# A change to a kernel

A Trainium2 kernel in Tile. Each change is traced through the code before it is run; then its result is given, and at the end why.

## The inputs

From the reference program:

~~~python
D_MODEL = 1024
BATCH = 1
SEQ = 512
DEPTH = 1
D_MIX = D_MODEL
D_SSM = D_MIX // 2
SSM_GROUP = 16
N_SSM_GROUPS = D_SSM // SSM_GROUP
SSM_STATE = 64
D_ATTN = D_MIX - D_SSM
HEAD_DIM = 64
N_HEADS = D_ATTN // HEAD_DIM
N_KV_HEADS = 2
KV_REP = N_HEADS // N_KV_HEADS
D_KV = N_KV_HEADS * HEAD_DIM
D_IN = D_SSM + D_ATTN + 2 * D_KV
WINDOW = 128
BLOCK = WINDOW
ROPE_THETA = 500000.0
ROPE_DIM = HEAD_DIM // 4
D_FF = ((8 * D_MODEL // 3 + 255) // 256) * 256
RES_HALF = 0.5
EPS = 1e-6
NEG_INF = -1e30
DT_MIN = 1e-3
DT_MAX = 1e-1
kernel_name = "hymba_s5_swa_sink_macaron"
F32 = jnp.float32
~~~

The reference program's inputs, by name, type and shape:

~~~text
x: float32 [1, 512, 1024]
ffn1_norm: float32 [1, 1024]
ffn1_w_gate: float32 [1, 1024, 2816]
ffn1_w_up: float32 [1, 1024, 2816]
ffn1_w_down: float32 [1, 2816, 1024]
mix_norm: float32 [1, 1024]
w_in: float32 [1, 1024, 1280]
ssm_A_re: float32 [1, 32, 64]
ssm_A_im: float32 [1, 32, 64]
ssm_log_dt: float32 [1, 32]
ssm_B_re: float32 [1, 32, 64, 16]
ssm_B_im: float32 [1, 32, 64, 16]
ssm_C_re: float32 [1, 32, 16, 64]
ssm_C_im: float32 [1, 32, 16, 64]
ssm_D: float32 [1, 512]
ssm_w_glu: float32 [1, 512, 512]
ssm_b_glu: float32 [1, 512]
attn_sinks: float32 [1, 8]
ssm_out_norm: float32 [1, 512]
attn_out_norm: float32 [1, 512]
w_out: float32 [1, 1024, 1024]
ffn2_norm: float32 [1, 1024]
ffn2_w_gate: float32 [1, 1024, 2816]
ffn2_w_up: float32 [1, 1024, 2816]
ffn2_w_down: float32 [1, 2816, 1024]
final_norm: float32 [1024]
~~~

## The kernel

This version passes the check below. Parts that the changes do not touch are left out, as marked.

~~~python
from contextlib import ExitStack
import numpy as np
import concourse.bacc as bacc
import concourse.bass as bass
import concourse.tile as tile
from concourse import mybir
from concourse.bass_utils import run_bass_kernel_spmd
F32 = mybir.dt.float32
F32R = mybir.dt.float32r
I32 = mybir.dt.int32
AF = mybir.ActivationFunctionType
ALU = mybir.AluOpType
AX = mybir.AxisListType
P = 128
D = 1024
L = 512
KT = D // P
DFF = 2816
NF = DFF // P
NG = 32
NP = NG // 2
SC = 16
T = 8
NCH = L // T
NH = 8
HD = 64
HALF = 8
EPS = 1e-6
FGROUPS = {1: ((0, 6), (6, 12), (12, 17), (17, 22)), 2: ((0, 6), (6, 12), (12, 18), (18, 22))}
HEADS = [0, 1, 4, 5, 2, 3, 6, 7]
# ... lines 31 to 36 stand in the diff
         "S4 S0 Q3 E4 S5 S1 S2 E0 E1 S3 E2 T0 Z1 E5 E3 S6 E6 T1 G0 G1 T2 T5 G2 V0 G3 N0 T3 S7 E7 T4 V1 T6 O0 "
         "D0 V2 T7 D1 D2 D3 V3 W0 M0 O1 W1 O2 W2 M1 O3 W3 X0 W4 N1 w2 W5 w0 X1 X2 X3 X4 W6 x0 w1 x1 w4 w3 w5 "
         "X5 X6 x2 w6 W7 x3 X7 x4 w7 x5 x6 x7")
ENGINES = ("higlu1=G hiout00=G loglu1=G loout00=G lowq3=G pt01=V pt11=V pt20=A pt21=V pt30=A pt31=V pt41=V "
         "pt51=V ql1=G ql3=G ro00=G ro02=G ro10=G ro11=V rope83=G s0000=G s0001=G s0010=G s0100=G s0101=G "
         "s1011=G s1111=G y001=A y011=A yh000=V yh100=V yh101=V yh111=V yl000=G yl010=G yl110=G zi0=V zr0=V "
         "zr1=V")
PIO2 = [float.fromhex("0x1.92p+0"), float.fromhex("0x1.fb4p-12"), float.fromhex("0x1.4442d18469899p-24")]
def lay_out(inp):
    g = {n: np.asarray(a, dtype=a.dtype) for n, a in inp.items()}
    c = np.ascontiguousarray
    out = {}
    out["xT"] = c(g["x"].reshape(L, D).T.reshape(KT, P, L))
    def wtiles(w):
        k, m = w.shape
        return w.reshape(k // P, P, m // P, P).transpose(2, 1, 0, 3)
    for i in (1, 2):
        gt = wtiles(g[f"ffn{i}_w_gate"][0])
# ... lines 55 to 60 stand in the diff
    out["gfin"] = c(np.tile(g["final_norm"][None, :], (P, 1)))
    w_in = g["w_in"][0]
    out["wu"] = c(wtiles(w_in[:, :512]))
    wq = w_in[:, 512:1024].reshape(D, 2, 4, HD).transpose(0, 2, 1, 3).reshape(D, 512)
    out["wq"] = c(wq.reshape(4, 2, P, 512).transpose(0, 2, 1, 3))
    out["wkv"] = c(w_in[:, 1024:].reshape(2, 4, P, 256).transpose(0, 2, 1, 3))
    out["wglu"] = c(wtiles(g["ssm_w_glu"][0]).reshape(2, 2, P, 4, P).transpose(0, 2, 1, 3, 4).reshape(2, P, 8, P))
    wo = wtiles(g["w_out"][0]).reshape(4, 2, P, 2, 4, P)
    out["wout"] = c(wo.transpose(3, 0, 2, 1, 4, 5).reshape(2, 4, P, 8, P))
    def cols(v):
        return v.reshape(-1, P).T
# ... lines 72 to 79 left out
    def pairs(a):
        return a.reshape(NP, 2 * 64, SC).transpose(1, 0, 2).reshape(P, NP * SC)
# ... lines 82 to 84 left out
    out["sC"] = c(np.stack([np.concatenate([cre, cim]).reshape(P, 512),
                            np.concatenate([cim, cre]).reshape(P, 512)], axis=1))
    cbd = np.zeros((2, 2, 64, NP, 2, SC), np.float32)
# ... lines 88 to 90 left out
    out["sCbd"] = c(cbd.reshape(2, P, 512).transpose(1, 0, 2))
    dp = np.zeros((P, NG, SC), np.float32)
    dd = g["ssm_D"][0].reshape(NG, SC)
    for ch in range(SC):
        dp[112 + ch, :, ch] = dd[:, ch]
    out["sD"] = c(dp.reshape(P, 512))
    inv = np.float32(500000.0) ** (-np.arange(HALF, dtype=np.float32) * np.float32(2.0) / np.float32(16.0))
    ang = np.arange(L, dtype=np.float32)[:, None] * inv.astype(np.float32)[None, :]
    cs, sn = np.cos(ang.astype(np.float64)), np.sin(ang.astype(np.float64))
    tab = np.concatenate([cs, cs, -sn, sn], axis=1).astype(np.float32)
    tab = tab.reshape(4, P, 32).transpose(1, 0, 2).reshape(P, 128)
# ... lines 102 to 106 left out
    out["cst"] = c(np.concatenate([np.eye(P), np.ones((P, P)), tab, mask, sgn], axis=1).astype(np.float32))
    return out
class Body:
    def __init__(self, ctx, tc, d, out):
        self.tc, self.nc, self.d, self.out = tc, tc.nc, d, out
        self.small = []
        self.engines = dict(kv.split("=") for kv in ENGINES.split())
# ... lines 114 to 120 stand in the diff
        nc = self.nc
        return {"V": nc.vector, "G": nc.gpsimd, "A": nc.scalar}[self.engines.get(key, default)]
    def copy(self, key, out, x, default="A"):
        e = self.eng(key, default)
        (e.copy if e is self.nc.scalar else e.tensor_copy)(out, x)
    def m2(self, dt=F32, name="m2"):
        return self.m2p.tile([P, 512], dt, name=name, tag="m2")
    def ps(self, name="ps"):
        return self.pp.tile([P, 512], F32, name=name, tag="ps")
    def tiny(self, n, name, dt=F32):
        return self.tp.tile([P, n], dt, name=name)
    def weight_tiles(self):
        return (self.wp.tile([P, 1024], F32, name="wraw"), self.wp.tile([P, 1024], F32R, name="whi"),
                self.wp.tile([P, 1024], F32R, name="wlo"))
    def weight_part(self, tiles, src, c0, c1, key=""):
        raw, hi, lo = (t[:, c0:c1] for t in tiles)
        self.nc.sync.dma_start(raw, src[:, c0:c1])
        self.copy("hi" + key, hi, raw)
        self.eng("lo" + key).tensor_tensor(lo, raw, hi.bitcast(F32), op=ALU.subtract)
    def weight(self, src, cols, key=""):
# ... lines 141 to 151 stand in the diff
        while self.small:
            self.small.pop(0)()
    def split_gain(self, x, g):
        nc = self.nc
        hi = self.m2(F32R, "hi")
        nc.scalar.activation(hi, x, AF.Copy, scale=g)
        lo = self.m2(F32R, "lo")
        nc.vector.scalar_tensor_tensor(lo, x, g, hi.bitcast(F32), op0=ALU.mult, op1=ALU.subtract)
        return hi, lo
    def split(self, x):
        nc = self.nc
        hi = self.m2(F32R, "hi")
        nc.scalar.copy(hi, x)
        lo = self.m2(F32R, "lo")
        nc.vector.tensor_tensor(lo, x, hi.bitcast(F32), op=ALU.subtract)
        return hi, lo
    def rsqrt(self, v, n):
# ... lines 169 to 171 left out
        for i in range(3):
# ... lines 173 to 176 left out
            z = self.tiny(n, "rs_y") if i < 2 else self.tp.tile([P, n], F32, name="rs_o", bufs=4)
# ... lines 178 to 180 left out
    def rstd_tok(self, pieces, dim, done):
        nc = self.nc
        pr = self.ps("pr")
        def mm(tt, i):
            nc.tensor.matmul(pr[:, tt:tt + 1], pieces[i][:, tt * P:(tt + 1) * P], self.ones[:, 0:1],
                             start=(i == 0), stop=(i == len(pieces) - 1))
        def last():
            v = self.tiny(4, "rs_v")
            nc.vector.tensor_scalar(v, pr[:, 0:4], 1.0 / dim, EPS, op0=ALU.mult, op1=ALU.add)
            done(self.rsqrt(v, 4))
        for tt in range(4):
            for i in range(len(pieces)):
                self.small.append(lambda tt=tt, i=i: mm(tt, i))
        self.small.append(last)
    def rstd_bcast(self, rtok):
        nc = self.nc
        hi, lo = self.tiny(4, "rb_h", F32R), self.tiny(4, "rb_l", F32R)
        nc.vector.tensor_copy(hi, rtok)
        nc.vector.tensor_tensor(lo, rtok, hi.bitcast(F32), op=ALU.subtract)
        pr = self.ps("prb")
        for n, r in enumerate((hi, lo)):
# ... lines 202 to 206 left out
            nc.tensor.matmul(pr, self.ones_r, dg, start=(n == 0), stop=(n == 1))
        r = self.m2(name="R")
        nc.scalar.copy(r, pr)
# ... lines 210 to 214 left out
        def add(self, x, last=False):
            b = self.b
            sq = b.m2(name="sq")
            b.nc.scalar.activation(sq, x, AF.Square)
            if self.acc is None:
                self.acc = sq
            else:
                b.nc.gpsimd.tensor_tensor(self.acc, self.acc, sq, op=ALU.add)
            if last:
                self.pieces = [self.acc]
    def consts(self):
        nc = self.nc
        self.cst = self.cp.tile([P, 641], F32, name="cst")
        self.gains = self.cp.tile([P, 52], F32, name="gains")
# ... lines 229 to 235 left out
        self.g_ffn1, self.g_mix, self.g_ffn2, self.g_fin = (gs[:, i * 8:i * 8 + 8] for i in range(4))
        self.g_ssm, self.g_attn, self.b_glu = (gs[:, 32 + i * 4:36 + i * 4] for i in range(3))
        self.sinks = gs[:, 44:52]
    def start(self):
        nc = self.nc
        self.prenorm(self.g_ffn1)
        self.x = [self.cp.tile([P, 512], F32, name=f"x{k}") for k in range(KT)]
        src = self.d["wgu1"][0]
        ws = [self.weight_tiles() for _ in range(2)]
        cuts = {0: (0, 2), 2: (2, 5), 5: (5, 8)}
        for k in range(KT):
            nc.sync.dma_start(self.x[k], self.d["xT"][k])
            if k in cuts:
                for gu in range(2):
                    self.weight_part(ws[gu], src[gu].rearrange("p k m -> p (k m)"), cuts[k][0] * P, cuts[k][1] * P)
            self.xg.append(self.split_gain(self.x[k], self.g_ffn1[:, k:k + 1]))
        self.first = [(w[1], w[2]) for w in ws]
    def first_norm(self):
        self.nc.sync.dma_start(self.cst, self.d["cst"])
        self.ones_r = self.cp.tile([P, P], F32R, name="ones_r")
        self.nc.vector.tensor_copy(self.ones_r, self.ones)
        for k in range(KT):
            self.ss.add(self.x[k], last=(k == KT - 1))
        self.norm_tok()
    def warm_up(self):
# ... lines 261 to 263 left out
        nc.scalar.activation(self.tiny(1, "warm"), z[:, 0:1], AF.Silu)
        ps = self.ps("warm")
        for _ in range(8):
            nc.tensor.matmul(ps, z[:, 0:P], z, start=True, stop=True)
    def prenorm(self, g):
        self.xg = []
        self.ss = self.SumSq(self)
        self.next_gain = g
    def prenorm_tile(self, m):
        g = self.next_gain
        if g is not None:
            self.xg.append(self.split_gain(self.x[m], g[:, m:m + 1]))
        self.ss.add(self.x[m], last=(m == KT - 1))
    def norm_tok(self):
        self.rstd_tok(self.ss.pieces, D, lambda r: setattr(self, "rtok", r))
    def norm_bcast(self):
        self.drain()
        self.R = self.rstd_bcast(self.rtok)
    def activate(self, pg, pu):
        nc = self.nc
        g = self.m2(name="g")
        nc.vector.tensor_tensor(g, pg, self.R, op=ALU.mult)
        s = self.m2(name="s")
        nc.scalar.activation(s, g, AF.Silu)
        u = self.m2(name="u")
        nc.vector.tensor_tensor(u, pu, self.R, op=ALU.mult)
        a = self.m2(name="a")
        nc.vector.tensor_tensor(a, s, u, op=ALU.mult)
        return self.split(a)
    def first_pair(self, i, wgu, xg):
        if i == 1:
            ws = self.first
            cuts = [(k, k + 1) for k in range(KT)]
        else:
            ws = [self.weight(wgu[0, gu].rearrange("p k m -> p (k m)"), 1024) for gu in range(2)]
            cuts = [(0, KT - 1), (KT - 1, KT)]
        pair = [self.ps("gu") for _ in range(2)]
        for k0, k1 in cuts:
            if i == 2 and k1 == KT:
                self.norm_tok()
            for (wh, wl), ps in zip(ws, pair):
                for k in range(k0, k1):
                    self.mm3(ps, wh[:, k * P:(k + 1) * P], wl[:, k * P:(k + 1) * P], xg[k][0], xg[k][1],
                             k == 0, k == KT - 1)
        return pair
    def ffn(self, i, next_gain, extra):
        nc = self.nc
        xg = self.xg
        wgu, wd = self.d[f"wgu{i}"], self.d[f"wd{i}"]
        def background():
# ... lines 314 to 320 stand in the diff
            pend = []
            for f in range(f0, f1):
                if f == 0:
                    pend.append(self.first_pair(i, wgu, xg))
                    continue
                pair = []
                for gu in range(2):
                    wh, wl = self.weight(wgu[f, gu].rearrange("p k m -> p (k m)"), 1024)
                    ps = self.ps("gu")
                    for k in range(KT):
                        self.mm3(ps, wh[:, k * P:(k + 1) * P], wl[:, k * P:(k + 1) * P], xg[k][0], xg[k][1],
                                 k == 0, k == KT - 1)
                    pair.append(ps)
                    hook = hooks.get((f, gu))
                    if hook:
                        hook()
                    else:
                        background()
                pend.append(pair)
                while pend and f >= ready:
# ... lines 341 to 348 stand in the diff
                wh, wl = self.weight(wd[m, :, f0:f1].rearrange("p k m -> p (k m)"), nf * P)
                ps = self.ps("dn")
                for j in range(nf):
                    self.mm3(ps, wh[:, j * P:(j + 1) * P], wl[:, j * P:(j + 1) * P], acts[j][0], acts[j][1],
                             j == 0, j == nf - 1)
                nc.vector.scalar_tensor_tensor(self.x[m], ps, 0.5, self.x[m], op0=ALU.mult, op1=ALU.add)
                if last:
                    self.prenorm_tile(m)
                else:
# ... lines 358 to 363 stand in the diff
        steps = []
        def step(f):
            steps.append(f)
            return f
        S = self
        def tt(out, a, b, op, eng=None):
            (eng or V).tensor_tensor(out, a, b, op=op)
# ... lines 371 to 386 left out
        def rint(out, a, scale):
            t = self.tiny(NG, "s_rint")
            ts(t, a, scale, ALU.mult, RND, ALU.add)
            ts(out, t, RND, ALU.subtract)
        def poly(out, r, cs, first):
            p = self.tiny(NG, "s_pl")
            ts(p, r, cs[0], ALU.mult)
            for cc in cs[1:]:
# ... lines 395 to 398 left out
        def exp(out, x):
# ... lines 400 to 412 left out
            tt(k2, k, k1, ALU.subtract)
# ... lines 414 to 419 left out
        prm = cp.tile([P, 3 * NG], F32, name="s_prm")
        are, aim, ldt = (prm[:, i * NG:(i + 1) * NG] for i in range(3))
        ar, ai, er, cs_, sn_, zr, zi = (cp.tile([P, NG], F32, name=f"s_{n}")
                                        for n in ("ar", "ai", "er", "c", "s", "zr", "zi"))
        @step
        def _():
# ... lines 426 to 434 left out
        def _():
# ... lines 436 to 444 left out
            for i, (v, c) in enumerate(((k, -c1), (K, -4096 * c2), (k, -c2), (K, -4096 * c3), (k, -c3))):
# ... lines 446 to 448 left out
            q = t32("q4")
# ... lines 450 to 466 left out
            tt(cs_, a, b, ALU.subtract)
# ... lines 468 to 474 left out
        def _():
# ... lines 476 to 482 left out
            for o, s1, s2, op in ((zr, nr, ai, ALU.add), (zi, ai, nr, ALU.subtract)):
# ... lines 484 to 488 left out
        pr = {n: cp.tile([P, NP], F32, name=f"p_{n}") for n in ("ar", "ai", "er", "c", "s", "zr", "zi")}
        @step
        def _():
            for n, src in (("ar", ar), ("ai", ai), ("er", er), ("c", cs_), ("s", sn_), ("zr", zr), ("zi", zi)):
                v = src.rearrange("p (q g) -> p q g", g=2)
                for g2 in range(2):
                    V.tensor_copy(pr[n][g2 * 64:g2 * 64 + 64], v[g2 * 64:g2 * 64 + 64, :, g2])
        def big(name):
            return cp.tile([P, 4096], F32, name=name, tag="big", bufs=2)
        S.big = big
        aB = big("aB").rearrange("p (r q s c) -> p r q s c", r=2, q=NP, s=T)
        def bc(v, n):
            k = v.shape[1]
            return v.rearrange("p (q o) -> p q o", o=1).broadcast_to([P, k, n])
        def half(t, i):
            return t[:, i * 256:(i + 1) * 256].rearrange("p (q c) -> p q c", q=NP)
        @step
        def _():
            sb = S.m2(name="sB")
            nc.sync.dma_start(sb, d["sB"])
            bre, bim = half(sb, 0), half(sb, 1)
            zrb, zib = bc(pr["zr"], SC), bc(pr["zi"], SC)
            t = S.m2(name="tB")
            t2 = S.m2(name="tB2")
            tt(half(t, 0), bre, zrb, ALU.mult, G)
            tt(half(t, 1), bim, zib, ALU.mult, G)
            tt(aB[:, 0, :, 7], half(t, 0), half(t, 1), ALU.subtract, G)
            tt(half(t2, 0), bim, zrb, ALU.mult, G)
            tt(half(t2, 1), bre, zib, ALU.mult, G)
            tt(aB[:, 1, :, 7], half(t2, 0), half(t2, 1), ALU.add, G)
        def chain_b(s):
            def f():
                arb, aib = bc(pr["ar"], SC), bc(pr["ai"], SC)
                x, y = aB[:, 0, :, s + 1], aB[:, 1, :, s + 1]
                t = S.m2(name="tB")
                t2 = S.m2(name="tB2")
                tt(half(t, 0), x, arb, ALU.mult, G)
                tt(half(t, 1), y, aib, ALU.mult, G)
                tt(aB[:, 0, :, s], half(t, 0), half(t, 1), ALU.subtract, G)
                tt(half(t2, 0), y, arb, ALU.mult, G)
                tt(half(t2, 1), x, aib, ALU.mult, G)
                tt(aB[:, 1, :, s], half(t2, 0), half(t2, 1), ALU.add, G)
            return f
        for s in range(T - 2, -1, -1):
            steps.append(chain_b(s))
        mv = big("matV")
        S.matV = [mv[:, r * 2048:(r + 1) * 2048] for r in range(2)]
        def matv(r, q4):
            def f():
                ps = S.ps("tV")
                for i in range(4):
                    q = q4 * 4 + i
                    nc.tensor.transpose(ps[:, i * P:(i + 1) * P], aB[:, r, q].rearrange("p s c -> p (s c)"), S.ident)
                (nc.scalar.copy if q4 % 2 else V.tensor_copy)(S.matV[r][:, q4 * 512:(q4 + 1) * 512], ps)
            return f
        for r in range(2):
            for q4 in range(4):
                steps.append(matv(r, q4))
# ... lines 547 to 549 left out
        def _():
# ... lines 551 to 556 left out
            st["ps"] = S.ps("qp")
            st["dd"] = dd
            def mm(q, r, c):
                nc.tensor.matmul(st["ps"][:, q * 32:(q + 1) * 32], aB[:, r, q].rearrange("p s c -> p (s c)"),
                                 c[:, q * 32:(q + 1) * 32], start=(r == 0), stop=(r == 1))
            for q in range(NP):
                for r, c in ((0, cr), (1, nci)):
                    S.small.append(lambda q=q, r=r, c=c: mm(q, r, c))
            S.small.append(toep)
        def toep():
            ps, dd = st["ps"], st["dd"]
            qs = S.m2(name="qs")
            tt(qs, ps, dd, ALU.add)
            z = S.m2(name="zero")
            V.memset(z, 0.0)
            nc.sync.dma_start(dz[:, :, T:].rearrange("c g b e -> c g (b e)"),
                              z[0:SC, 0:112].rearrange("p (o x) -> p o x", o=1).broadcast_to([SC, NG, 112]))
# ... lines 574 to 582 stand in the diff
            tt(s2, s, s, ALU.mult)
            tt(cs2, c, s, ALU.mult)
            cn, sn = self.tiny(NP, "q_cn"), self.tiny(NP, "q_sn")
            tt(cn, c2, s2, ALU.subtract)
            ts(sn, cs2, 2.0, ALU.mult)
            a, b, f = self.tiny(NP, "q_a"), self.tiny(NP, "q_b"), self.tiny(NP, "q_f")
            tt(a, cn, cn, ALU.mult)
            tt(b, sn, sn, ALU.mult)
            m = self.tiny(NP, "q_m")
            tt(m, a, b, ALU.add)
            ts(f, m, -0.5, ALU.mult, 1.5, ALU.add)
            co, so = self.tiny(NP, "q_co"), self.tiny(NP, "q_so")
# ... lines 595 to 598 left out
        def _():
            e2, e4, e8 = (self.tiny(NP, f"e{n}") for n in (2, 4, 8))
            tt(e2, pr["er"], pr["er"], ALU.mult)
            tt(e4, e2, e2, ALU.mult)
            tt(e8, e4, e4, ALU.mult)
            G.tensor_copy(S.rho, bc(e8, NCH))
            G.memset(S.rho[:, :, 0:1], 0.0)
            c, s = pr["c"], pr["s"]
            for _ in range(3):
                c, s = square(c, s)
            st["c"], st["s"] = c, s
            G.memset(S.ec[:, :, 0:1], 1.0)
            G.memset(S.es[:, :, 0:1], 0.0)
        def double(n):
            def f():
                c, s = st["c"], st["s"]
                cb, sb = bc(c, n), bc(s, n)
                e, i = S.ec[:, :, 0:n], S.es[:, :, 0:n]
                v = [S.m2(name=f"tE{j}")[:, :NP * n].rearrange("p (q n) -> p q n", q=NP) for j in range(4)]
                tt(v[0], e, cb, ALU.mult, G)
                tt(v[1], i, sb, ALU.mult, G)
                tt(S.ec[:, :, n:2 * n], v[0], v[1], ALU.subtract, G)
                tt(v[2], e, sb, ALU.mult, G)
                tt(v[3], i, cb, ALU.mult, G)
                tt(S.es[:, :, n:2 * n], v[2], v[3], ALU.add, G)
                if 2 * n < NCH:
# ... lines 625 to 627 left out
        while n < NCH:
            steps.append(double(n))
            n *= 2
        @step
        def _():
            S.drain()
            S.matC = big("matC").rearrange("p (g s c) -> p g s c", g=NG, s=T)
            pq = [S.m2(name="sC") for _ in range(2)]
# ... lines 636 to 642 left out
        def chain_c(j):
            def f():
# ... lines 645 to 651 left out
                if j < T:
# ... lines 653 to 656 left out
                    tt(yn, t[0], t[1], ALU.subtract, G)
# ... lines 658 to 660 left out
        for j in range(1, T + 1):
            steps.append(chain_c(j))
        return steps
    def load_matT(self, _):
        self.matT = self.big("matT").rearrange("p (g x) -> p g x", g=NG)
# ... lines 666 to 668 left out
    def mixing(self):
        nc, d = self.nc, self.d
        V, A, G, PE = nc.vector, nc.scalar, nc.gpsimd, nc.tensor
        xg = self.xg
        self.du = self.dp.tile([512, 512], F32, name="du")
        self.U = {}
        self.S = {}
        pu, pq, qs, ks, hold = {}, [], {}, {}, {}
        self.v = self.m2(name="v").rearrange("p (t c) -> p t c", t=4)
        self.kH = [self.m2(F32R, "kH") for _ in range(2)]
        self.kL = [self.m2(F32R, "kL") for _ in range(2)]
# ... lines 680 to 684 left out
        self.attn = [(self.m2(F32R, "ah"), self.m2(F32R, "al")) for _ in range(4)]
# ... lines 686 to 689 left out
        def u_mm(m):
            wh, wl = self.weight(d["wu"][m].rearrange("p k m -> p (k m)"), 1024, f"u{m}")
            pu[m] = self.ps("pu")
            for k in range(KT):
                self.mm3(pu[m], wh[:, k * P:(k + 1) * P], wl[:, k * P:(k + 1) * P], xg[k][0], xg[k][1],
                         k == 0, k == KT - 1)
        def norm(i):
            (self.norm_bcast if i else self.norm_tok)()
        def tok_mm(wname, c, n, nk):
            key = (wname, c)
            if c == 0:
                hold[wname] = [self.ps("pt") for _ in range(4)]
            wh, wl = self.weight(d[wname][c].rearrange("p k m -> p (k m)"), 1024, f"{wname}{c}")
            for kk in range(nk):
                k = c * nk + kk
                for t in range(4):
                    xs = [xg[k][i][:, t * P:(t + 1) * P] for i in range(2)]
                    wsl = slice(kk * n, (kk + 1) * n)
                    o = hold[wname][t][:, 0:n]
                    PE.matmul(o, xs[0], wh[:, wsl], start=(k == 0), stop=False)
                    PE.matmul(o, xs[0], wl[:, wsl], start=False, stop=False)
                    PE.matmul(o, xs[1], wh[:, wsl], start=False, stop=(k == KT - 1))
        def k_out(_):
            for t in range(4):
                r = self.rtok[:, t:t + 1]
                ps = hold["wkv"][t]
                kt = self.tp.tile([P, 2, HD], F32, name="kt", bufs=4)
                A.activation(kt.rearrange("p h e -> p (h e)"), ps[:, 0:P], AF.Copy, scale=r)
                if self.eng(f"v{t}", "A") is A:
                    A.activation(self.v[:, t], ps[:, P:2 * P], AF.Copy, scale=r)
# ... lines 720 to 722 left out
                ks[t] = kt
        def k_t(_):
            ps = self.ps("tk")
            for t in range(4):
                PE.transpose(ps[:, t * P:(t + 1) * P], ks[t].rearrange("p h e -> p (h e)"), self.ident)
            for kv in range(2):
                rows, other = (slice(r * 64, r * 64 + 64) for r in (kv, 1 - kv))
                hi = self.kH[kv].bitcast(F32)
                A.copy(self.kH[kv][rows], ps[rows])
                A.copy(self.kH[kv][other], ps[rows])
                V.tensor_tensor(self.kL[kv][rows], ps[rows], hi[rows], op=ALU.subtract)
        def q_out(t):
# ... lines 735 to 738 left out
            A.activation(q.rearrange("p h e -> p (h e)"), hold["wq"][t], AF.Copy, scale=hold["rq"][:, t:t + 1])
            self.apply_rope(q, t, NH)
            qs[t] = q
        def q_t(t):
# ... lines 743 to 747 left out
            e, src = self.eng(f"ql{t}"), ps
            if e is G:
                src = self.m2(name="qraw")
# ... lines 751 to 756 left out
        def out_half(half, m):
# ... lines 758 to 762 left out
            for k in range(4):
                c = ((m % 2) * 4 + k) * P
                src = (self.s2, self.attn)[half][k]
# ... lines 766 to 769 left out
            self.eng(f"w{m}", "G").tensor_tensor(self.x[m], t, self.x[m], op=ALU.add)
# ... lines 771 to 796 left out
    def apply_rope(self, t, tt, nh):
        V = self.eng(f"rope{nh}{tt}")
# ... lines 799 to 806 left out
    def ssm_state(self, h):
        nc = self.nc
        V, G, PE = nc.vector, nc.gpsimd, nc.tensor
# ... lines 810 to 818 left out
        ec, es, rho = (t[:, h * 8:(h + 1) * 8].rearrange("p q n -> p (q n)") for t in (self.ec, self.es, self.rho))
        t = [self.m2(name=f"ri{i}") for i in range(4)]
        V.tensor_tensor(t[0], pv[0], ec, op=ALU.mult)
        V.tensor_tensor(t[1], pv[1], es, op=ALU.mult)
        V.tensor_tensor(t[2], pv[1], ec, op=ALU.mult)
        V.tensor_tensor(t[3], pv[0], es, op=ALU.mult)
        zr, zi = self.m2(name="zr"), self.m2(name="zi")
        self.eng(f"zr{h}", "G").tensor_tensor(zr, t[0], t[1], op=ALU.add)
        self.eng(f"zi{h}", "G").tensor_tensor(zi, t[2], t[3], op=ALU.subtract)
        wr, wi = self.m2(name="wr"), self.m2(name="wi")
        V.tensor_tensor_scan(wr, rho, zr, 0.0, op0=ALU.mult, op1=ALU.add)
        V.tensor_tensor_scan(wi, rho, zi, 0.0, op0=ALU.mult, op1=ALU.add)
# ... lines 831 to 834 left out
        self.S[h] = []
# ... lines 836 to 846 left out
    def ssm_out(self, h):
        nc = self.nc
        A, V, PE = nc.scalar, nc.vector, nc.tensor
        U = self.U[h]
        yg = self.cp.tile([P, T, 8, SC], F32, name="yg", tag="u4", bufs=2)
        for i in range(2):
            ps = self.ps("py")
# ... lines 854 to 861 left out
            A.activation(yg[:, :, i * 4:(i + 1) * 4].rearrange("p s g c -> p g s c"),
# ... lines 863 to 865 left out
    def ssm_out_t(self, h):
        nc = self.nc
        A, V, PE = nc.scalar, nc.vector, nc.tensor
        yg = self.yg[h]
        for m2 in range(2):
            m = 2 * h + m2
            self.y[m], self.ys[m] = self.m2(name="y"), (self.m2(F32R, "yh"), self.m2(F32R, "yl"))
        for j in range(2):
# ... lines 874 to 878 left out
            for m2 in range(2):
                m = 2 * h + m2
                y, hi, lo = (t[:, j * 256:(j + 1) * 256] for t in (self.y[m], *self.ys[m]))
                sv = lambda t: t.rearrange("p (s n) -> p s n", s=4)
                key = f"{h}{j}{m2}"
                self.copy("yh" + key, sv(hi), pv[:, :, m2])
                self.copy("y" + key, sv(y), pv[:, :, m2], "V")
                self.eng("yl" + key).tensor_tensor(lo, y, hi.bitcast(F32), op=ALU.subtract)
    def glu(self, m):
        nc = self.nc
        if m % 2 == 0:
            self.wg = self.weight(self.d["wglu"][m // 2].rearrange("p k m -> p (k m)"), 1024, f"glu{m // 2}")
        ps = self.ps("glu")
        for k in range(4):
            c = ((m % 2) * 4 + k) * P
            self.mm3(ps, self.wg[0][:, c:c + P], self.wg[1][:, c:c + P], self.ys[k][0], self.ys[k][1], k == 0, k == 3)
        sg = self.m2(name="sg")
        nc.scalar.activation(sg, ps, AF.Sigmoid, bias=self.b_glu[:, m:m + 1])
# ... lines 897 to 899 left out
        self.ss_ssm.add(y2, last=(m == 3))
        self.y2.append(y2)
# ... lines 902 to 916 left out
    def scores(self, i):
        b, half = divmod(i, 2)
        nc = self.nc
        V, PE = nc.vector, nc.tensor
# ... lines 921 to 923 left out
        tiny = lambda n: self.tp.tile([P, 4], F32, name=n, bufs=6)
        mx = tiny("mx")
        sc = []
        for pr in range(2):
            ps = self.ps("sc")
            for j in range(2):
                h = HEADS[half * 4 + pr * 2 + j]
# ... lines 931 to 936 left out
            for j in range(2):
                c = pr * 2 + j
                V.tensor_tensor_reduce(s[:, j * 256:j * 256 + W], ps[:, j * 256:j * 256 + W], mask, 1.0, -3.0e38,
                                       op0=ALU.add, op1=ALU.max, accum_out=mx[:, c:c + 1])
            sc.append(s)
        sink = self.sinks[:, half * 4:half * 4 + 4]
        m, ng, ds = tiny("m"), tiny("ng"), tiny("ds")
        V.tensor_tensor(m, mx, sink, op=ALU.max)
        V.tensor_scalar(ng, m, -1.0, None, op0=ALU.mult)
        V.tensor_tensor(ds, sink, m, op=ALU.subtract)
        self.sc[i] = (sc, ng, ds)
    def softmax(self, i):
        b, half = divmod(i, 2)
        nc = self.nc
        V, A = nc.vector, nc.scalar
        W = P if b == 0 else 2 * P
        sc, ng, ds = self.sc[i]
        tiny = lambda n: self.tp.tile([P, 4], F32, name=n, bufs=6)
        sums, es, den = tiny("sums"), tiny("es"), tiny("den")
        prs = []
        for pr, s in enumerate(sc):
            p = self.m2(name="pr")
            for j in range(2):
                c = pr * 2 + j
                A.activation(p[:, j * 256:j * 256 + W], s[:, j * 256:j * 256 + W], AF.Exp, bias=ng[:, c:c + 1],
                             accum_out=sums[:, c:c + 1])
            prs.append(p)
        A.activation(es, ds, AF.Exp)
        V.tensor_tensor(den, sums, es, op=ALU.add)
        if half == 0:
            self.rec[b] = self.tp.tile([P, NH], F32, name="rec", bufs=4)
        V.reciprocal(self.rec[b][:, half * 4:half * 4 + 4], den)
        self.probs[i] = prs
    def probs_t(self, i):
        b, half = divmod(i, 2)
# ... lines 972 to 975 left out
        for pr, p in enumerate(self.probs[i]):
# ... lines 977 to 982 left out
            self.copy(f"pt{i}{pr}", pt[:, :2 * W], ps[:, :2 * W], "VA"[pr])
            pts.append(pt)
        self.pts[i] = pts
    def values(self, b):
        nc = self.nc
        V, A, PE = nc.vector, nc.scalar, nc.tensor
# ... lines 989 to 991 left out
        for n, h in enumerate(HEADS):
# ... lines 993 to 1001 left out
        A.activation(self.m2(name="sq"), ya, AF.Square, accum_out=self.ssq[:, b:b + 1])
        self.ya[b] = ya
    def attn_out(self, b):
        nc = self.nc
        yn = self.ya[b]
        ps = self.ps("ty")
        for k in range(4):
            nc.tensor.transpose(ps[:, k * P:(k + 1) * P], yn[:, k * P:(k + 1) * P], self.ident)
        for n in range(4):
            k = HEADS[2 * n] // 2
            g = self.g_attn[:, k:k + 1]
            hi, lo = (a[:, b * P:(b + 1) * P] for a in self.attn[k])
# ... lines 1014 to 1035 stand in the diff
        po, xt = {}, {}
        for tb in range(2):
            for c in range(2):
                direct = (tb, c) == (1, 1)
                ps = self.ps("po")
                for k in range(4):
                    xk = self.x[c * 4 + k][:, 256 + tb * P:256 + (tb + 1) * P]
                    o = ps[:, k * P:(k + 1) * P]
                    if direct:
# ... lines 1045 to 1047 left out
                if direct:
                    po[tb, c] = ps
                else:
                    xt[tb, c] = self.m2(name="xt")
                    nc.scalar.copy(xt[tb, c], ps)
        dn = {}
        def down(m, js):
# ... lines 1055 to 1062 stand in the diff
            down(m, range(nf - 1))
        acc = None
        xs = []
        for m in range(KT):
            down(m, range(nf - 1 if m < early else 0, nf))
            x = self.x[m][:, 0:256]
            nc.vector.tensor_tensor(x, dn[m], x, op=ALU.add)
            sq = self.m2(name="sq")[:, 0:256]
            nc.scalar.activation(sq, x, AF.Square)
            xs.append(self.m2(name="xs")[:, 0:256])
            nc.scalar.activation(xs[m], x, AF.Copy, scale=self.g_fin[:, m:m + 1])
            if m == 0:
                acc = sq
            elif m < KT - 1:
                nc.vector.tensor_tensor(acc, acc, sq, op=ALU.add)
        def rstd_t():
            v = self.tiny(2, "rs_v2")
            for tt in range(2):
                pr = self.ps("pr")
                for n, s in enumerate((acc, sq)):
                    ins = nc.tensor.matmul(pr[:, 0:1], s[:, tt * P:(tt + 1) * P], self.ones[:, 0:1],
                                           start=(n == 0), stop=(n == 1))
                nc.vector.tensor_scalar(v[:, tt:tt + 1], pr[:, 0:1], 1.0 / D, EPS, op0=ALU.mult, op1=ALU.add)
            self.rt = self.rsqrt(v, 2)
            return ins
        def bcast_t():
# ... lines 1089 to 1094 left out
            nc.scalar.copy(rb, prb)
            for m in range(KT):
                o = self.m2(name="o")[:, 0:256]
                nc.gpsimd.tensor_tensor(o, xs[m], rb, op=ALU.mult)
                nc.sync.dma_start(self.out[0][m], o)
            return ins
        def rsqrt_scaled(v):
            y = self.tiny(1, "rt_y")
            nc.vector.tensor_scalar(y.bitcast(I32), v.bitcast(I32), -0.5, 1597463007.0, op0=ALU.mult, op1=ALU.add)
            for c in (3.0, 12.0, 768.0):
# ... lines 1105 to 1107 left out
                nc.vector.scalar_tensor_tensor(z, w, c, y, op0=ALU.subtract, op1=ALU.mult)
# ... lines 1109 to 1112 left out
        for tb in range(2):
            t = slice(256 + tb * P, 256 + (tb + 1) * P)
            s = [self.tiny(1, f"rt_s{c}") for c in range(2)]
            for c in range(2):
                direct = (tb, c) in po
                ps = po[tb, c] if direct else self.ps("po")
                cs = slice(c * 512, (c + 1) * 512)
                for j in range(nf):
                    hi, lo = acts[j][0][:, t], acts[j][1][:, t]
                    mm = nc.tensor.matmul
# ... lines 1123 to 1131 stand in the diff
                    nc.vector.tensor_tensor(xn, ps, xt[tb, c], op=ALU.add)
                    ps = xn
                nc.scalar.activation(self.m2(name="sq"), ps, AF.Square, accum_out=s[c])
                if c == 0:
                    v0 = self.tiny(1, "rt_v0")
                    nc.vector.tensor_scalar(v0, s[0], 1.0 / D, EPS, op0=ALU.mult, op1=ALU.add)
                    xg = self.m2(name="xg")
                    nc.vector.tensor_tensor(xg, ps, gb[:, cs], op=ALU.mult)
            v = self.tiny(1, "rt_v")
            nc.vector.scalar_tensor_tensor(v, s[1], 1.0 / D, v0, op0=ALU.mult, op1=ALU.add)
            r = rsqrt_scaled(v)
            o = [self.m2(name="o") for _ in range(2)]
            nc.scalar.activation(o[0], xg, AF.Copy, scale=r)
# ... lines 1145 to 1147 left out
def kernel(**inputs):
    arrs = lay_out(inputs)
    nc = bacc.Bacc("TRN2", target_bir_lowering=False, num_devices=1)
    d = {n: nc.dram_tensor(n, a.shape, F32, kind="ExternalInput").ap() for n, a in arrs.items()}
    out = [nc.dram_tensor("out0", (KT, P, 256), F32, kind="ExternalOutput").ap(),
           nc.dram_tensor("out1", (2, P, D), F32, kind="ExternalOutput").ap()]
    with tile.TileContext(nc, schedule_with_timeline_sim=True) as tc, ExitStack() as ctx:
        b = Body(ctx, tc, d, out)
        b.warm_up()
        b.consts()
# ... lines 1158 to 1164 stand in the diff
~~~

## The check

Each version is built for the chip and then run in the instruction-level simulator with its race detector on. The run must end, and the outputs must be finite and agree with the reference within bounds. A version can fail by a data race, a semaphore race, a deadlock, NaN or inf, wrong values, a read of memory that it has not written, or a refusal by the build. The simulator fills memory that was never written with NaN and refuses most reads of bytes that still belong to an earlier tile. Tile gives a tile its slot at its first write; tiles of one tag take their slots in the order in which the code first writes them, while other ready work may be reordered; a deadlock over slots is found when the kernel is built.

## Change 1, to the kernel above

~~~diff
--- before.py
+++ after.py
@@ -31,6 +31,7 @@
 TAIL_EARLY = 0
 PR_AT = (0, 0, 1)
 PRB_AT = (0, 1, 3)
+NCL = 4
 SCALED = -1.0 / 8192.0
 RND = 12582912.0
 ORDER = ("R0 K0 U1 K1 U0 R1 u0 U2 U3 u1 k0 l0 C0 u2 u3 P0 l1 t0 C1 P1 C2 L0 C3 q0 q3 Y0 q2 q1 Q2 Y1 Z0 Q0 Q1 "
@@ -55,6 +56,10 @@
         up = wtiles(g[f"ffn{i}_w_up"][0])
         out[f"wgu{i}"] = c(np.stack([gt, up], axis=1))
         out[f"wd{i}"] = c(wtiles(g[f"ffn{i}_w_down"][0]))
+    gu = out.pop("wgu2")
+    out["wgu2"] = c(gu[:NCL])
+    pr = gu[NCL:].reshape((NF - NCL) // 2, 2, 2, P, 2, 4 * P)
+    out["wgs2"] = c(pr.transpose(0, 2, 1, 3, 4, 5).reshape((NF - NCL) // 2, 2, 2, P, 8 * P))
     f0 = FGROUPS[2][-1][0]
     out["wdt"] = c(g["ffn2_w_down"][0, f0 * P:].reshape(NF - f0, P, D))
     out["wd2"] = c(out["wd2"][:, :, :f0])
@@ -114,7 +119,7 @@
         self.cp = ctx.enter_context(tc.tile_pool(name="cp", bufs=1))
         self.wp = ctx.enter_context(tc.tile_pool(name="wp", bufs=3))
         self.tp = ctx.enter_context(tc.tile_pool(name="tp", bufs=2))
-        self.m2p = ctx.enter_context(tc.tile_pool(name="m2p", bufs=45))
+        self.m2p = ctx.enter_context(tc.tile_pool(name="m2p", bufs=43))
         self.pp = ctx.enter_context(tc.tile_pool(name="pp", bufs=8, space=bass.MemoryType.PSUM))
         self.dp = ctx.enter_context(tc.tile_pool(name="dp", bufs=1, space=bass.MemoryType.DRAM))
     def eng(self, key, default="V"):
@@ -141,11 +146,11 @@
         t = self.weight_tiles()
         self.weight_part(t, src, 0, cols, key)
         return t[1][:, :cols], t[2][:, :cols]
-    def mm3(self, out, wh, wl, xh, xl, start, stop):
+    def mm3(self, out, wh, wl, xh, xl, start, stop, **kw):
         mm = self.nc.tensor.matmul
-        mm(out, wh, xh, start=start, stop=False)
-        mm(out, wh, xl, start=False, stop=False)
-        mm(out, wl, xh, start=False, stop=stop)
+        mm(out, wh, xh, start=start, stop=False, **kw)
+        mm(out, wh, xl, start=False, stop=False, **kw)
+        mm(out, wl, xh, start=False, stop=stop, **kw)
         if self.small:
             self.small.pop(0)()
     def drain(self):
@@ -314,7 +319,7 @@
             if extra:
                 extra.pop(0)()
         groups = FGROUPS[i]
-        hooks = {1: {(1, 1): self.first_norm, (2, 1): self.norm_bcast}, 2: {(1, 1): self.norm_bcast}}[i]
+        hooks = {(1, 1): self.first_norm, (2, 1): self.norm_bcast}
         ready = max(hooks)[0]
         for gi, (f0, f1) in enumerate(groups):
             acts = []
@@ -341,8 +346,6 @@
                     acts.append(self.activate(*pend.pop(0)))
             last = gi == len(groups) - 1
             if last:
-                if i == 2:
-                    return self.tail(f0, acts)
                 self.prenorm(next_gain)
             nf = f1 - f0
             for m in range(KT):
@@ -358,6 +361,164 @@
                     background()
         while extra:
             extra.pop(0)()
+    def down(self, wd, f0, f1, acts, after):
+        nf = f1 - f0
+        for m in range(KT):
+            wh, wl = self.weight(wd[m, :, f0:f1].rearrange("p k m -> p (k m)"), nf * P)
+            ps = self.ps("dn")
+            for j in range(nf):
+                self.mm3(ps, wh[:, j * P:(j + 1) * P], wl[:, j * P:(j + 1) * P], acts[j][0], acts[j][1],
+                         j == 0, j == nf - 1)
+            self.nc.vector.scalar_tensor_tensor(self.x[m], ps, 0.5, self.x[m], op0=ALU.mult, op1=ALU.add)
+            after()
+    def quarters(self):
+        nc, cp = self.nc, self.cp
+        V, A, G = nc.vector, nc.scalar, nc.gpsimd
+        h = []
+        def scaled():
+            for k in range(KT):
+                t = self.m2(name="h")
+                V.scalar_tensor_tensor(t, self.x[k], self.g_ffn2[:, k:k + 1], self.R, op0=ALU.mult, op1=ALU.mult)
+                h.append((t[:, 0:256], t[:, 256:512]))
+        big = [cp.tile([P, 4, 1024], F32R, name="xq", tag="big", bufs=2) for _ in range(2)]
+        homes = [b[:, i] for b in big for i in range(4)]
+        homes += [cp.tile([P, 1024], F32R, name="xr", tag="rce", bufs=3) for _ in range(3)]
+        homes += [cp.tile([P, 1024], F32R, name="xu", tag="u4", bufs=2) for _ in range(2)]
+        homes += [cp.tile([P, 1024], F32R, name="xx")]
+        names = ("b11", "b21", "b22", "t1", "n2", "t3", "t4")
+        self.xq = {n: [t.rearrange("p (k c) -> p k c", k=4) for t in homes[2 * i:2 * i + 2]]
+                   for i, n in enumerate(names)}
+        def split(n, ks, x, sign):
+            hi, lo = (t[:, ks] for t in self.xq[n])
+            if sign > 0:
+                A.copy(hi, x)
+                V.tensor_tensor(lo, x, hi.bitcast(F32), op=ALU.subtract)
+            else:
+                A.mul(hi, x, -1.0)
+                V.scalar_tensor_tensor(lo, x, -1.0, hi.bitcast(F32), op0=ALU.mult, op1=ALU.subtract)
+        def sums(ks):
+            e, d, t2, t4 = (self.m2(name=n).rearrange("p (k c) -> p k c", k=2) for n in ("qe", "qd", "q2", "q4"))
+            for i, k in enumerate(ks):
+                (b11, b12), (b21, b22) = h[k], h[k + 4]
+                G.tensor_tensor(e[:, i], b12, b11, op=ALU.subtract)
+                G.tensor_tensor(t2[:, i], b22, e[:, i], op=ALU.subtract)
+                G.tensor_tensor(d[:, i], b22, b12, op=ALU.subtract)
+                G.tensor_tensor(t4[:, i], t2[:, i], b21, op=ALU.subtract)
+            sl = slice(ks[0], ks[0] + 2)
+            return [("n2", sl, t2, -1), ("t1", sl, e, -1), ("t3", sl, d, 1), ("t4", sl, t4, 1)]
+        todo = []
+        def plain(n, row, col):
+            for k in range(4):
+                split(n, k, h[4 * row + k][col], 1)
+        def combos(i):
+            for t in todo[i]:
+                split(*t)
+        return [scaled, lambda: todo.append(sums((0, 1))), lambda: todo.append(sums((2, 3))),
+                lambda: plain("b11", 0, 0), lambda: plain("b21", 1, 0), lambda: combos(0), lambda: combos(1),
+                lambda: plain("b22", 1, 1)]
+    def pair_weights(self, j, gu):
+        nc = self.nc
+        src = self.d["wgs2"][j, gu]
+        raw = self.wp.tile([P, 1024], F32, name="wraw")
+        nc.sync.dma_start(raw, src[0])
+        a = [[raw[:, i * 512:(i + 1) * 512] for i in range(2)], [self.m2(name="wb") for _ in range(2)]]
+        for i in range(2):
+            nc.sync.dma_start(a[1][i], src[1][:, i * 512:(i + 1) * 512])
+        s = [self.m2(name=f"s{n}") for n in range(4)]
+        add = lambda o, x, y: nc.gpsimd.tensor_tensor(o, x, y, op=ALU.add)
+        add(s[0], a[1][0], a[1][1])
+        add(s[1], s[0], a[0][0])
+        add(s[2], a[0][0], a[1][0])
+        add(s[3], s[1], a[0][1])
+        return [a[0][0], a[0][1], s[1], s[0], s[2], s[3], a[1][1]]
+    def pair(self, j):
+        nc = self.nc
+        V, A = nc.vector, nc.scalar
+        ws = [self.pair_weights(j, gu) for gu in range(2)]
+        xs = ("b11", "b21", "n2", "t1", "t3", "b22", "t4")
+        bank = ("a", "b", "a", "c", "a", "c", "a")
+        new = (1, 1, 0, 1, 0, 0, 0)
+        ps = [{}, {}]
+        ab = [(self.m2(name="fa"), self.m2(name="fb")) for _ in range(2)]
+        for n in range(7):
+            for gu in range(2):
+                if gu == 0:
+                    parts = [self.wp.tile([P, 1024], F32R, name=x) for x in ("whi", "wlo")]
+                wh, wl = (t[:, gu * 512:(gu + 1) * 512] for t in parts)
+                A.copy(wh, ws[gu][n])
+                V.tensor_tensor(wl, ws[gu][n], wh.bitcast(F32), op=ALU.subtract)
+                if new[n]:
+                    ps[gu][bank[n]] = self.ps("gu" + bank[n])
+                o = ps[gu][bank[n]][:, 0:256]
+                xh, xl = self.xq[xs[n]]
+                for k in range(4):
+                    self.mm3(o, wh[:, k * P:(k + 1) * P], wl[:, k * P:(k + 1) * P], xh[:, k], xl[:, k],
+                             bool(new[n]) and k == 0, k == 3, skip_group_check=True)
+                fa, fb = ab[gu]
+                a, b, c = (ps[gu][x][:, 0:256] if x in ps[gu] else None for x in "abc")
+                c11, c12, c21, c22 = fa[:, 0:256], fa[:, 256:512], fb[:, 0:256], fb[:, 256:512]
+                if n == 0:
+                    A.copy(c11, a)
+                elif n == 1:
+                    V.tensor_tensor(c11, b, c11, op=ALU.add)
+                elif n == 2:
+                    A.copy(c12, a)
+                elif n == 3:
+                    A.copy(c22, c)
+                elif n == 4:
+                    V.tensor_tensor(c22, a, c22, op=ALU.add)
+                elif n == 5:
+                    V.tensor_tensor(c12, c, c12, op=ALU.add)
+                    if gu == 0:
+                        A.activation(fa, fa, AF.Silu)
+                    else:
+                        V.tensor_tensor(fa, fa, ab[0][0], op=ALU.mult)
+                elif gu == 0:
+                    A.activation(c21, a, AF.Silu, scale=-1.0)
+                    A.activation(c22, c22, AF.Silu, scale=-1.0)
+                else:
+                    ga = ab[0][1]
+                    V.scalar_tensor_tensor(c22, c22, -1.0, ga[:, 256:512], op0=ALU.mult, op1=ALU.mult)
+                    V.scalar_tensor_tensor(c21, a, -1.0, ga[:, 0:256], op0=ALU.mult, op1=ALU.mult)
+        return [self.split(t) for t in ab[1]]
+    def ffn2(self):
+        xg, wgu, wd = self.xg, self.d["wgu2"], self.d["wd2"]
+        prep, acts, pend = [], [], []
+        for gi, (f0, f1) in enumerate(FGROUPS[2]):
+            acts = []
+            f = f0
+            while f < f1:
+                if f >= NCL:
+                    acts += self.pair((f - NCL) // 2)
+                    f += 2
+                    if gi == len(FGROUPS[2]) - 1 and f == f1 - 2:
+                        self.tail_weights(0)
+                    continue
+                if f == 0:
+                    pend.append(self.first_pair(2, wgu, xg))
+                else:
+                    got = []
+                    for gu in range(2):
+                        wh, wl = self.weight(wgu[f, gu].rearrange("p k m -> p (k m)"), 1024)
+                        ps = self.ps("gu")
+                        for k in range(KT):
+                            self.mm3(ps, wh[:, k * P:(k + 1) * P], wl[:, k * P:(k + 1) * P], xg[k][0], xg[k][1],
+                                     k == 0, k == KT - 1)
+                        got.append(ps)
+                        if (f, gu) == (1, 0):
+                            self.norm_bcast()
+                            prep = self.quarters()
+                        for _ in range(2):
+                            if prep:
+                                prep.pop(0)()
+                    pend.append(got)
+                    while pend:
+                        acts.append(self.activate(*pend.pop(0)))
+                f += 1
+            if gi == len(FGROUPS[2]) - 1:
+                self.tail_weights(1)
+                return self.tail(f0, acts)
+            self.down(wd, f0, f1, acts, lambda: None)
     def prep_steps(self):
         nc, cp, tp, d = self.nc, self.cp, self.tp, self.d
         V, G = nc.vector, nc.gpsimd
@@ -574,9 +735,7 @@
             for s in range(T):
                 nc.sync.dma_start(dz[:, :, s], qs[s * SC:(s + 1) * SC].rearrange("p (g e) -> p g e", g=NG))
         S.dz = dz
-        S.rho = cp.tile([P, NP, NCH], F32, name="rho")
-        S.ec = cp.tile([P, NP, NCH], F32, name="ec")
-        S.es = cp.tile([P, NP, NCH], F32, name="es")
+        S.rho, S.ec, S.es = (cp.tile([P, NP, NCH], F32, name=n, tag="rce", bufs=3) for n in ("rho", "ec", "es"))
         def square(c, s):
             c2, s2, cs2 = (self.tiny(NP, f"q_{n}") for n in ("c2", "s2", "cs"))
             tt(c2, c, c, ALU.mult)
@@ -1014,22 +1173,37 @@
             nc.scalar.activation(hi, ps[:, n * P:(n + 1) * P], AF.Copy, scale=g)
             nc.vector.scalar_tensor_tensor(lo, ps[:, n * P:(n + 1) * P], g, hi.bitcast(F32),
                                            op0=ALU.mult, op1=ALU.subtract)
-    def tail(self, f0, acts):
-        nc = self.nc
-        nf = NF - f0
+    def tail_weights(self, half):
+        nc = self.nc
         wd = self.d["wdt"]
-        his, los = [], []
-        for j in range(nf):
-            raw = self.wp.tile([P, D], F32, name="wraw")
-            nc.sync.dma_start(raw, wd[j])
-            if j % 4 == 0:
-                bh = self.cp.tile([P, 4 * D], F32R, name="tailhi", tag="big", bufs=2)
-                bl = self.cp.tile([P, 4 * D], F32R, name="taillo", tag="big", bufs=2)
-            hi, lo = (b[:, (j % 4) * D:(j % 4 + 1) * D] for b in (bh, bl))
+        nf = wd.shape[0]
+        cs = slice(half * 512, (half + 1) * 512)
+        if half == 0:
+            self.tail_w = [[None, None] for _ in range(nf)], [[None, None] for _ in range(nf)]
+            self.tail_raw = []
+            for j in range(0, nf, 2):
+                raw = self.wp.tile([P, 2, 512], F32, name="wraw")
+                nc.sync.dma_start(raw, wd[j:j + 2, :, cs].rearrange("j p c -> p j c"))
+                self.tail_raw.append(raw)
+            homes = [[self.wp.tile([P, 2, 512], F32R, name=n) for n in ("whi", "wlo")] for j in range(0, nf, 2)]
+        else:
+            for j in range(0, nf, 2):
+                raw = self.wp.tile([P, 2, 512], F32, name="wraw")
+                nc.sync.dma_start(raw, wd[j:j + 2, :, cs].rearrange("j p c -> p j c"))
+                self.tail_raw.append(raw)
+            b = self.cp.tile([P, 2, 2, 2, 512], F32R, name="tailw", tag="big", bufs=2)
+            homes = [[b[:, n, i] for n in range(2)] for i in range(nf // 2)]
+        for i, (hi, lo) in enumerate(homes):
+            raw = self.tail_raw.pop(0)
             nc.scalar.activation(hi, raw, AF.Copy, scale=0.5)
             nc.vector.scalar_tensor_tensor(lo, raw, 0.5, hi.bitcast(F32), op0=ALU.mult, op1=ALU.subtract)
-            his.append(hi)
-            los.append(lo)
+            for jj in range(2):
+                self.tail_w[0][2 * i + jj][half] = hi[:, jj]
+                self.tail_w[1][2 * i + jj][half] = lo[:, jj]
+    def tail(self, f0, acts):
+        nc = self.nc
+        nf = NF - f0
+        his, los = self.tail_w
         gb = self.cp.tile([P, D], F32, name="gb", tag="u4", bufs=2)
         nc.sync.dma_start(gb, self.d["gfin"])
         nc.vector.tensor_scalar(gb, gb, SCALED, None, op0=ALU.mult)
@@ -1055,8 +1229,8 @@
             if m not in dn:
                 dn[m] = self.ps("dn")[:, 0:256]
             for j in js:
-                c = slice(m * P, (m + 1) * P)
-                self.mm3(dn[m], his[j][:, c], los[j][:, c], acts[j][0][:, 0:256], acts[j][1][:, 0:256],
+                hf, c = m // 4, slice(m % 4 * P, (m % 4 + 1) * P)
+                self.mm3(dn[m], his[j][hf][:, c], los[j][hf][:, c], acts[j][0][:, 0:256], acts[j][1][:, 0:256],
                          j == 0, j == nf - 1)
         early = TAIL_EARLY
         for m in range(early):
@@ -1123,9 +1297,9 @@
                     with ExitStack() as st:
                         if behind is not None:
                             st.enter_context(self.tc.issue_after(behind.ins))
-                        mm(ps, hi, his[j][:, cs], start=(j == 0 and not direct), stop=False)
-                    mm(ps, hi, los[j][:, cs], start=False, stop=False)
-                    mm(ps, lo, his[j][:, cs], start=False, stop=(j == nf - 1))
+                        mm(ps, hi, his[j][c], start=(j == 0 and not direct), stop=False)
+                    mm(ps, hi, los[j][c], start=False, stop=False)
+                    mm(ps, lo, his[j][c], start=False, stop=(j == nf - 1))
                     behind = step[tb, c, j]() if (tb, c, j) in step else behind
                 if not direct:
                     xn = self.m2(name="xn")
@@ -1158,7 +1332,7 @@
         b.start()
         b.ffn(1, b.g_mix, b.prep_steps())
         b.mixing()
-        b.ffn(2, None, [])
+        b.ffn2()
     r = run_bass_kernel_spmd(nc, [arrs], core_ids=[0])
     a, b = (r.results[0][n] for n in ("out0", "out1"))
     return np.concatenate([a.reshape(D, 256).T, b.reshape(256, D)])[None]
~~~

### Trace

1. Hunks in order.
- `NCL = 4`.
- `lay_out`: `wgu2` cut to 4 tiles; new `wgs2` of shape (9, 2, 2, 128, 1024).
- `m2p` bufs 45 to 43.
- `mm3` passes `**kw`.
- `ffn`: hooks for FFN 1 only; tail call removed.
- New `down`, `quarters` (tags big, rce, u4, xx, m2), `pair_weights` (wraw, m2), `pair` (whi, wlo, ps, m2), `ffn2`.
- `rho`, `ec`, `es` move to tag `rce`, bufs 3.
- `tail_weights(half)` split from `tail` (wraw, whi, wlo, big).
- Tail indexes `his[j][hf]`, `his[j][c]`.
- `kernel` calls `ffn2`.

2. Layout. `gu[4:]` is [18, gu, P, KT, P], reshaped to [j, fi, gu, P, kh, 512], transposed to [j, gu, fi, P, kh, 512]. So `src[0]` is tile f, `src[1]` tile f+1, and `a[fi][kh]` is A11, A12, A21, A22. Pairs: f=4 gives j=0, f=6..10 j=1..3, f=12..16 j=4..6, f=18, 20 j=7, 8; all within 9.

3. SBUF and shapes. `m2p` gives back 4096 bytes per partition and `xx` takes 1024 × 4 = 4096. `xq` is 16 KiB as `big` was, `xr` 4 KiB equals 16 × 64 × 4, `xu` 4 KiB equals 8 × 8 × 16 × 4, `tailw` is 4096 × 4. Net growth is zero. `homes` has 8 + 3 + 2 + 1 = 14 entries for 7 names, each [P, 4, 256].

4. When does `prep` run? At (1,0) `norm_bcast` drains the queue and sets `R` before `scaled` reads it. Two pops each at (1,0), (1,1), (2,0), (2,1) spend all 8 steps: `scaled`, sums 0; sums 1, b11; b21, combos 0; combos 1, b22. Every `xq` half is written before `pair(0)`. `scaled` reads `self.x` before the first `down` writes it. The old hook stood at (1,1); moved to (1,0), PSUM holds the first pair (2), `pr`, one `gu`, `prb`: at most 5 of 8.

5. Is the algebra right? With e = B12−B11, t2 = B22−e, d = B22−B12, t4 = t2−B21; n2 = −t2, t1 = −e. Weights: s0 = A21+A22, s1 = s0+A11, s2 = A11+A21, s3 = s1+A12. Winograd needs S2 = A21+A22−A11, S3 = A11−A21, S4 = A12−S2, but `add` is `ALU.add` throughout. The banks are tested directly.
- n=0: a = A11·B11; n=1: b = A12·B21; c11 = a+b, right.
- n=2: a += s1·(B12−B11−B22). n=3: c = s0·(B11−B12). n=5: c += s3·B22.
- c12 = a + c. B11: A11 − s1 + s0 = 0. B12: s1 − s0 = A11. B22: −s1 + s3 = A12. Right.
- n=4: a += s2·(B22−B12). c22 = a + c(n=3). B11: 0. B12: s1 − s2 − s0 = −A21. B22: −s1 + s2 = −A22. So c22 = −C22, undone by `scale=-1.0` and `-1.0`.
- n=6: a += A22·(B22−B12+B11−B21). Before it a has B11: −s0 + ... precisely A11 − s1 = −A21−A22; B12: s1 − s2 = A22; B22: −A22. After it B11: −A21; B12: 0; B22: 0; B21: −A22. So a = −C21, also negated on read.
The suspicion closes: the signs were moved to the B side. `h` already carries `R`, so `pair` rightly omits it.

6. PSUM in `pair`. Bank a is read after n=0, 2, 4, 6 and accumulated onto with `start=False`. Each of a, b, c is its own `ps` tile with one start, at k=0 of its `new` step. The Trainium skill, PSUM — Partial Sum Buffer, states that the last flag leaves the written-bits set and that a synchronised read mid-group is allowed; Tile orders read against the next matmul. Each DVE add has one PSUM input. Six banks per pair; b is freed at n=1. The body of the group check is not printed; `skip_group_check=True` addresses it.

7. wp slots in an ordinary pair. `wraw`: two raws, live to n=1. `parts`: one whi/wlo tile per n, halves written by gu 0 and gu 1, read by matmuls of that n only. Three slots rotate freely.

8. wp slots in the last group. After `pair(7)`, f = 20 = f1 − 2, so `tail_weights(0)` runs. It takes 2 `wraw` tiles, freed by their own splits, then 2 whi and 2 wlo tiles, read only in `tail`. One slot of each remains for `pair(8)`: parts n+1 waits for the matmuls of n, which need parts n, `xq` and a bank. The tail homes are written earlier in code and need slots held by parts 4..6 of `pair(7)`, which finish unaided. `pair(8)` raws follow once tail raws are split. Serial but no cycle. `tail_weights(1)` takes a `big` slot: the first `xq` (b11, b21) is last read at n=1 of `pair(8)`, so it frees. `gb` takes a `u4` slot after t3 at n=4 or t4 hi at n=6. This closes without deadlock.

9. Tail indices. `homes[i] = [b[:, 0, i], b[:, 1, i]]`, each [P, 2, 512], matching `raw`. `tail_w[.][2i+jj][half]` covers j=0..3 and both halves. `tail_raw` is emptied after half 0. `his[j][m // 4][:, (m % 4)·128...]` is column m·128 of the old tile, and `his[j][c]` is the old `[:, cs]`.

10. Are 43 `m2` slots enough? Tiles that must be live together:
- At (1,0): xg 16, R 1, h 8, sums 4 = 29.
- At (1,1): activations of f=0, 1 come later in code than sums 1 and b11: 33, then acts 4 and up to 4 temporaries = 41. PSUM: pairs f=0, 1 hold 4 banks.
- f=2: h 8, sums 8, xg 16, R, acts 4 = 37. `combos(0)` frees 4; `combos(1)` frees 4; h[0..3] die after b11 and sums, so the true peak is lower, about 37 at (1,1). h[4..7] die at b22.
- `pair(0)`: acts 8, wb 4, s 8, ab 4, split 4 = 28; xg is dead after f=3.
- Third pair of a group: acts 8 + 20 = 28.
FFN 1 and `mixing` also lose two slots. The peak of `mixing` depends on `ORDER` and on lines 771 to 796, which are left out, so it cannot be formed. FFN 1 holds xg 16, R, acts 12, temporaries 4 and some prep tiles, about 38.

11. Slots inherited by `quarters`. `xq` needs both `big` slots, `xr` all three `rce` slots, `xu` both `u4` slots. Their holders (matC, matT, rho/ec/es, yg) are read in `mixing`, which precedes in code and needs nothing from FFN 2. `rho`, `ec`, `es` are three tiles in three slots.

12. Operands. GpSimd touches only `m2` and `wraw` tiles in SBUF. F32R destinations are written by ACT and DVE, never by a DMA; `wb` and `wraw` are F32. `A.mul(hi, x, -1.0)` then lo = −x − hi is the residual of −x. In-place ops (`fa, fa`; `c22, c22`) overlap exactly. c21 is first written at n=6, c12 at n=2, c22 at n=3, so `fa` is full at n=5 and `fb` at the split. `ab[0][0]` holds the Silu before gu 1 reads it at n=5.

13. Precision. Each operand keeps the hi/lo split and fp32 accumulation; the combination inflates rounding by a small factor only.

14. Weighing. No printed line gives a certain fault. Possible ones, by order met: a build deadlock from 43 `m2` slots in `mixing`, then a tolerance miss. The riskiest new access is the accumulation onto bank a after it was read, closed by `bool(new[n]) and k == 0` with one tile per bank. The forecast is a pass.

Verdict before the run: it passes the check (chance of passing: 70 in 100).

### Result

The version passed the check.

## Why change 1 passed

A near version deadlocked:

~~~text
DeadlockException: Deadlock detected!
Tile wraw_5702 (needed by I-5704, InstDMACopy from kernel.py::424) is waiting for a slot of tag 'wraw' (without tag= or offset=, a tile's tag is its name) of pool 'wp' (bufs=3); all of that tag's slots are held by wraw_5689, wraw_5690, wraw_5701.
Tile gb_8890 (needed by I-8891, InstDMACopy from kernel.py::1203) is waiting for a slot of tag 'u4' of pool 'cp' (bufs=2); all of that tag's slots are held by xu_5403, xu_5404.
If the tiles on a line above must be live at the same time, raise bufs= for their tag or give some of them another tag.
  line 1323, in kernel: with tile.TileContext(nc, schedule_with_timeline_sim=True) as tc, ExitStack() as ctx:
~~~

From that version to this one (the hunks that bear on the fault; 2 others are left out):

~~~diff
--- before.py
+++ after.py
@@ -420,8 +420,9 @@
         nc = self.nc
         src = self.d["wgs2"][j, gu]
-        raw = [self.wp.tile([P, 1024], F32, name="wraw") for _ in range(2)]
-        for f in range(2):
-            nc.sync.dma_start(raw[f], src[f])
-        a = [[r[:, i * 512:(i + 1) * 512] for i in range(2)] for r in raw]
+        raw = self.wp.tile([P, 1024], F32, name="wraw")
+        nc.sync.dma_start(raw, src[0])
+        a = [[raw[:, i * 512:(i + 1) * 512] for i in range(2)], [self.m2(name="wb") for _ in range(2)]]
+        for i in range(2):
+            nc.sync.dma_start(a[1][i], src[1][:, i * 512:(i + 1) * 512])
         s = [self.m2(name=f"s{n}") for n in range(4)]
         add = lambda o, x, y: nc.gpsimd.tensor_tensor(o, x, y, op=ALU.add)
@@ -442,5 +443,9 @@
         for n in range(7):
             for gu in range(2):
-                wh, wl = self.split(ws[gu][n])
+                if gu == 0:
+                    parts = [self.wp.tile([P, 1024], F32R, name=x) for x in ("whi", "wlo")]
+                wh, wl = (t[:, gu * 512:(gu + 1) * 512] for t in parts)
+                A.copy(wh, ws[gu][n])
+                V.tensor_tensor(wl, ws[gu][n], wh.bitcast(F32), op=ALU.subtract)
                 if new[n]:
                     ps[gu][bank[n]] = self.ps("gu" + bank[n])
~~~

The place most open to failure is the `wraw` tag of pool `wp`, which has `bufs=3`. The rule comes from the message: tiles of a tag that must be live together need that many slots.

In the near version `pair_weights` took two `wraw` tiles per call. `ws = [self.pair_weights(j, gu) for gu in range(2)]` therefore asked for 4 before the `n` loop. The message shows `wraw_5702` waiting while `wraw_5689`, `wraw_5690` and `wraw_5701` hold all 3 slots.

None of the three could free. Gu 0's first raw supplies `a[0][1]`, read at n=1, and its second supplies `a[1][1]`, read at n=6. Gu 1's first raw supplies its own `a[0][1]`, also read at n=1. Gu 1's `s` tiles need the fourth raw, and they are `m2` tiles written in code before the loop's `split` tiles, also `m2`. Tiles of one tag are first written in code order, so the loop could not start. The `gb` line is likely a consequence, since `xu` is last read in `pair`.

This version takes one raw per call, `raw = self.wp.tile([P, 1024], F32, name="wraw")`, and loads the second weight tile into two `self.m2(name="wb")` tiles. A pair then holds 2 of 3 slots, both last read at n=1.

On a chip. No chip run of this version is shown, and a pass in the simulator leaves that open.

The trace in hindsight. Step 7 decided it: two `wraw` tiles per pair, last read at n=1, against 3 slots.

Step 10 is false at "split 4 = 28" and at "acts 8 + 20 = 28", where `wb` and `s` are counted live with the split; as an upper bound for one pair both stand.

The result settles the `m2` count in `mixing` at 43 slots, the tolerance, and the slot handovers in the last group. Step 6 rested on the unprinted group check. Steps 10 and 11 rested on left-out lines of `mixing`.

To carry over. When a change loads several weight tiles ahead of a loop that reads them late, count the tiles of each tag that must be live together before the first one's last read and compare with `bufs`. Include cycles through a second tag whose tiles are first written in code order.
